# A change to a kernel

A Trainium2 kernel in Tile for eight cores. Each change is traced through the code before it is run; then its result is given, and at the end why.

## The inputs

From the reference program:

~~~python
D_MODEL = 1024
BATCH = 1
SEQ = 256
DEPTH = 2
N_MIXERS = 2
N_POOL_GROUPS = 4
POOL_GROUP = D_MODEL // N_POOL_GROUPS
POOL_WINDOWS = (2, 4, 8, 16)
N_HEADS = 16
QK_NOPE = 64
QK_ROPE = 32
V_HEAD = 64
Q_LORA = D_MODEL // 4
KV_LORA = D_MODEL // 8
ROPE_THETA = 10000.0
D_FF = 11 * D_MODEL // 4
Q_BLOCK = 128
EPS = 1e-6
N_MOD = 9
N_POOL_LAYERS = (DEPTH + 1) // 2
N_MLA_LAYERS = DEPTH // 2
ATTN_SCALE = (QK_NOPE + QK_ROPE) ** -0.5
kernel_name = "hybrid_pool_mla_macaron_encoder"
_drawn_inputs = setup_float32
def setup_float32(seed: int = 0) -> dict:
    key = jax.random.key(0)
    ks = jax.random.split(key, 20)
    n = jax.random.normal
    f32 = jnp.float32
    return {
        "x": n(ks[0], (BATCH, SEQ, D_MODEL), f32),
        "c": n(ks[1], (BATCH, D_MODEL), f32),
        "ada_w": n(ks[2], (DEPTH, D_MODEL, N_MOD * D_MODEL), f32) * (0.5 * D_MODEL ** -0.5),
        "ada_b": n(ks[3], (DEPTH, N_MOD * D_MODEL), f32) * 0.01,
        "norm_g": 1.0 + 0.05 * n(ks[4], (DEPTH, 6, D_MODEL), f32),
        "ffn_w_in": n(ks[5], (DEPTH, 2, D_MODEL, 2 * D_FF), f32) * D_MODEL ** -0.5,
        "ffn_w_out": n(ks[6], (DEPTH, 2, D_FF, D_MODEL), f32) * D_FF ** -0.5,
        "pool_w": n(ks[7], (N_POOL_LAYERS, N_POOL_GROUPS, POOL_GROUP, POOL_GROUP), f32) * POOL_GROUP ** -0.5,
        "pool_b": n(ks[8], (N_POOL_LAYERS, N_POOL_GROUPS, POOL_GROUP), f32) * 0.01,
        "pool_scale": 1.0 + 0.05 * n(ks[9], (N_POOL_LAYERS, D_MODEL), f32),
        "mla_w_in": n(ks[10], (N_MLA_LAYERS, D_MODEL, Q_LORA + KV_LORA + QK_ROPE), f32) * D_MODEL ** -0.5,
        "mla_q_norm": 1.0 + 0.05 * n(ks[11], (N_MLA_LAYERS, Q_LORA), f32),
        "mla_kv_norm": 1.0 + 0.05 * n(ks[12], (N_MLA_LAYERS, KV_LORA), f32),
        "mla_w_uq": n(ks[13], (N_MLA_LAYERS, Q_LORA, N_HEADS, QK_NOPE + QK_ROPE), f32) * Q_LORA ** -0.5,
        "mla_w_uk": n(ks[14], (N_MLA_LAYERS, KV_LORA, N_HEADS, QK_NOPE), f32) * KV_LORA ** -0.5,
        "mla_w_uv": n(ks[15], (N_MLA_LAYERS, KV_LORA, N_HEADS, V_HEAD), f32) * KV_LORA ** -0.5,
        "mla_w_o": n(ks[16], (N_MLA_LAYERS, N_HEADS * V_HEAD, D_MODEL), f32) * (N_HEADS * V_HEAD) ** -0.5,
    }
def setup_float32(seed=0):
    import zlib
    import numpy as np
    out = dict(_drawn_inputs(seed))
    spreads = {}
    factors = {'pool_b': 4.215, 'mla_q_norm': 5.6}
    for name, (base, spread) in spreads.items():
        noise = np.random.default_rng([zlib.crc32(name.encode()), seed]).standard_normal(out[name].shape)
        drawn = base * np.exp(spread * noise) if base else spread * noise
        out[name] = __import__('jax').numpy.asarray(drawn.astype(out[name].dtype))
    for name, factor in factors.items():
        out[name] = (out[name] * factor).astype(out[name].dtype)
    return out
def setup_inputs():
    return {k: jnp.asarray(v).astype(jnp.bfloat16) for k, v in setup_float32(0).items()}
~~~

## The kernel

This version passes the check below.

~~~python
import math
import numpy as np
from concourse import mybir
import concourse.bass as bass
from concourse.masks import make_identity
ALU = mybir.AluOpType
AF = mybir.ActivationFunctionType
BF = mybir.dt.bfloat16
F32 = mybir.dt.float32
P = 128
NS = 2
TT = 256 // NS
T = TT // 8
HALO = 8
WIN = T + 2 * HALO
NCH = TT + 2 * HALO
NT = NS * T
DFF = 352
FT = ((0, 128), (128, 128), (256, 96))
POOL_WINDOWS = (2, 4, 8, 16)
SCALE = float((64 + 32) ** -0.5)
EPS = 1e-6
SET_LE = "natural_log_exp_and_others"
def input_shard_spec():
    return {"ffn_w_out": (None, None, ("core_a", "core_b", "hbm"), None)}
def _tables():
    inv = 1.0 / (10000.0 ** (np.arange(0, 32, 2, dtype=np.float32) / 32.0))
    ang = np.arange(256, dtype=np.float32)[:, None] * inv[None, :].astype(np.float32)
    cos, sin = np.cos(ang).astype(np.float32), np.sin(ang).astype(np.float32)
    ncol = 2 * NT + NS * 4 * T + NS * WIN
    tab = np.zeros((8, P, ncol), np.float32)
    for r in range(8):
        toks = np.concatenate([s * TT + r * T + np.arange(T) for s in range(NS)])
        c = cos[toks].T
        sn = sin[toks].T
        tab[r, :, 0:NT] = np.tile(np.concatenate([c, c], 0), (4, 1))
        tab[r, :, NT:2 * NT] = np.tile(np.concatenate([-sn, sn], 0), (4, 1))
        o = 2 * NT
        for s in range(NS):
            t = s * TT + r * T + np.arange(T)
            for w in POOL_WINDOWS:
                hi = np.clip(t + w // 2, 0, 256)
                lo = np.clip(t - w // 2, 0, 256)
                tab[r, :, o:o + T] = (1.0 / (hi - lo).astype(np.float32))[None, :]
                o += T
        for s in range(NS):
            t = s * TT + r * T - HALO + np.arange(WIN)
            tab[r, :, o:o + WIN] = ((t >= 0) & (t < 256)).astype(np.float32)[None, :]
            o += WIN
    return tab.reshape(8 * P, ncol)
def bc(ap, dim, n):
    a = ap.unsqueeze(dim)
    shape = list(a.shape)
    shape[dim] = n
    return a.broadcast_to(shape)
PE, ACT, DVE = "PE", "ACT", "DVE"
GAP = {PE: 200, ACT: 150, DVE: 130}
class Thread:
    def __init__(self, gen, ready):
        self.gen, self.ready, self.want, self.done = gen, ready, None, False
class Driver:
    def __init__(self, warm=None):
        self.free = {PE: 0.0, ACT: 0.0, DVE: 0.0}
        self.warm = warm
    def run(self, gens):
        threads = [Thread(g, 0.0) for g in gens]
        joins = {}
        def advance(i, th):
            while True:
                try:
                    w = th.gen.send(th.last) if getattr(th, "last", None) is not None else next(th.gen)
                except StopIteration:
                    th.done = True
                    return
                th.last = None
                if isinstance(w, (int, float)):
                    th.ready += w
                elif isinstance(w, tuple):
                    th.want = w
                    return
                elif isinstance(w, Thread):
                    th.want = w
                    return
                else:
                    t = Thread(w, th.ready)
                    threads.insert(threads.index(th) + 1, t)
                    advance(0, t)
                    th.last = t
        for th in list(threads):
            advance(0, th)
        while True:
            for th in list(threads):
                while not th.done and isinstance(th.want, Thread) and th.want.done:
                    th.ready = max(th.ready, th.want.ready)
                    advance(0, th)
            live = [th for th in threads if not th.done and not isinstance(th.want, Thread)]
            if not live:
                break
            th = min(live, key=lambda q: (max(q.ready, self.free[q.want[0]]) + (q.want[3] if len(q.want) > 3 else 0)))
            e, ns = th.want[0], th.want[1]
            start = max(th.ready, self.free[e])
            if e == PE and self.warm:
                idle = start - self.free[e]
                self.warm(int(max(0.0, idle - 100) * 0.65 / 131))
            self.free[e] = start + ns
            th.ready = start + (ns + GAP[e] if len(th.want) == 2 or th.want[2] else 0)
            advance(0, th)
def kernel(tc, ins, outs):
    nc = tc.nc
    groups = [list(range(8))]
    pid = nc.sync.partition_id()
    tab_np = _tables()
    NTAB = tab_np.shape[1]
    tab_d = nc.inline_tensor(tab_np)
    with (
        tc.sbuf_pool(name="cst", bufs=1) as cst,
        tc.sbuf_pool(name="wk", bufs=1) as wk,
        tc.psum_pool(name="pg", bufs=5) as pg,
        tc.psum_pool(name="pt", bufs=2) as pt,
        tc.psum_pool(name="pw", bufs=1) as pwm,
    ):
        py = pg
        mod_r = [cst.tile([P, 8, 3], F32, name=f"modr{i}") for i in range(6)]
        NPC = 2
        CPP = 8 // NPC
        rv, hall = {}, {}
        for f in range(4):
            w = WIN if f == 0 else T
            for s in range(NS):
                for q in range(NPC):
                    rv[f, s, q] = cst.tile([P, 8, CPP, w], BF, name=f"rv{f}{s}{q}")
                if f > 0:
                    hall[f, s] = cst.tile([P, 8, 8, T], BF, name=f"hall{f}{s}")
        h0 = cst.tile([P, 8, 256 + 2 * HALO], BF, name="h0", tag="h0")
        h0v = [h0[:, :, HALO + s * TT:HALO + (s + 1) * TT] for s in range(NS)]
        ckr = cst.tile([P, 2, 8, NT], BF, name="ckr")
        oall = [[nc.dram_tensor(f"oall{i}", [8, T, 512], BF) for i in range(2)], [cst.tile([T, 8, 512], BF, name=f"oall1{i}") for i in range(2)]]
        shared = [t[:] if not isinstance(t, bass.AP) else t for t in [*mod_r, *rv.values(), *hall.values(), *h0v, ckr, *sum(oall, [])]]
        with tc.collective(replica_groups=groups, shared_outs=shared, sems=len(shared)) as cc, tc.manual_schedule():
            sems = iter(cc.sems)
            def gather(out, in_, pat):
                s = next(sems)
                inc = cc.remote_dma_broadcast_einops(out, in_, remote_sem=s, repeat=pat)
                cc.wait_inc(s, inc, acquire=[out])
            def alltoall(out, in_, pat):
                s = next(sems)
                inc = cc.remote_dma_broadcast_einops(out, in_, remote_sem=s, rearrange=pat)
                cc.wait_inc(s, inc, acquire=[out])
            def load(out, in_, gate=None):
                d = nc.sync.dma_start(out=out, in_=in_)
                if gate is not None:
                    tc.add_manual_dep(d.ins, gate.ins.name, mybir.DependencyInfo(mybir.DependencyClass.Sync, mybir.DependencyReason.DATA), reason="pace the loads")
            queue = []
            def later(cost, out, in_):
                queue.append((cost, out, in_))
            plan = {"f0": (3, 6), "h1": (1, 2), "f1": (3, 3), "h2": (3, 2), "f2": (3, 4)}
            def pump(n, gate):
                for _ in range(n):
                    _, out, in_ = queue.pop(0)
                    load(out, in_, gate)
                    gate = None
            cin = cst.tile([27, P], BF, name="cin")
            load(cin[0:8, :], ins["c"][0].rearrange("(k p) -> k p", p=P))
            w2_0 = cst.tile([P, 3, 1024], BF, name="w2_0", tag="w2_0")
            for t in range(2):
                load(w2_0[:, t, :], ins["ffn_w_out"][0, 0, t * P:(t + 1) * P, :])
            xd = ins["x"][0]
            x_in = cst.tile([NT, 1024], BF, name="x_in")
            load(x_in[:], xd.rearrange("(s t) f -> s t f", s=NS)[:, bass.ds(pid * T, T), :])
            ada = [cst.tile([P, 8, 384], BF, name=f"ada{i}", tag=f"ada{i % 3}") for i in range(6)]
            def load_ada(i, fn=later):
                l, sub = i // 3, i % 3
                src = ins["ada_w"][l, :, bass.ds(pid * 384 + sub * 3072, 384)].rearrange("(k p) f -> p k f", p=P)
                fn(2383, ada[i][:], src)
            def now(cost, out, in_):
                load(out, in_)
            load_ada(0, now)
            gin = cst.tile([96, P], BF, name="gin")
            load(gin[:], ins["norm_g"].rearrange("l n (k p) -> (l n k) p", p=P))
            bin_ = [cst.tile([72, P], BF, name=f"bin{l}") for l in range(2)]
            for l in range(2):
                load(bin_[l][:], ins["ada_b"][l].rearrange("(k p) -> k p", p=P))
            tab = cst.tile([P, NTAB], F32, name="tab")
            x_halo = cst.tile([NS * 2 * HALO, 1024], BF, name="x_halo")
            def load_small(gate):
                load(tab[:], tab_d[bass.ds(pid * P, P), :], gate)
                near = xd[bass.ds(pid * T + T, HALO), :]
                near = bass.AP(near.tensor, near.offset, [[(TT - HALO - T) * 1024, 2], [1024, HALO], [1, 1024]])
                load(x_halo[0:2 * HALO, :], near)
                load(x_halo[2 * HALO:3 * HALO, :], xd[bass.ds((pid * T + 256 - HALO) % 256, HALO), :])
                load(x_halo[3 * HALO:4 * HALO, :], xd[bass.ds((pid * T + TT + T) % 256, HALO), :])
            nc.gpsimd.dma_start(out=cin[8:16, :], in_=ins["pool_b"][0].rearrange("g (k p) -> (g k) p", p=P))
            nc.gpsimd.dma_start(out=cin[16:24, :], in_=ins["pool_scale"][0].rearrange("(k p) -> k p", p=P))
            nc.gpsimd.dma_start(out=cin[24:26, :], in_=ins["mla_q_norm"][0].rearrange("(k p) -> k p", p=P))
            nc.gpsimd.dma_start(out=cin[26:27, :], in_=ins["mla_kv_norm"][0].rearrange("(k p) -> k p", p=P))
            w1 = [cst.tile([P, 8, 2, DFF], BF, name=f"w1_{f}", tag=f"w1_{f % 2}") for f in range(4)]
            w2 = [w2_0] + [cst.tile([P, 3, 1024], BF, name=f"w2_{f}", tag=f"w2_{f % 2}") for f in range(1, 4)]
            def load_w1(f, g, fn=later):
                l, i = f // 2, f % 2
                src = ins["ffn_w_in"][l, i, :, bass.ds(pid * DFF + g * 2816, DFF)].rearrange("(k p) f -> p k f", p=P)
                for k in (0, 4):
                    fn(1093, w1[f][:, k:k + 4, g, :], src[:, k:k + 4, :])
            def load_w2(f, fn=later):
                l, i = f // 2, f % 2
                for t, (o, m) in enumerate(FT):
                    if f == 0 and t < 2:
                        continue
                    fn(800, w2[f][0:m, t, :], ins["ffn_w_out"][l, i, o:o + m, :])
            load_w1(0, 0)
            pump(2, None)
            load_w1(0, 1)
            load_w2(0)
            load_ada(1)
            load_ada(2)
            pw = cst.tile([P, 4, 2, 256], BF, name="pw", tag="pw")
            later(1589, pw[:], ins["pool_w"][0].rearrange("g (k p) d -> p g k d", p=P))
            load_w1(1, 0)
            load_w1(1, 1)
            load_w2(1)
            win = cst.tile([P, 8, 416], BF, name="win")
            wuq = cst.tile([P, 2, 16, 96], BF, name="wuq")
            wuk = cst.tile([P, 16, 64], BF, name="wuk")
            wuv = cst.tile([P, 16, 64], BF, name="wuv")
            wo = cst.tile([P, 8, 1024], BF, name="wo")
            load_ada(3)
            load_w1(2, 0)
            load_w1(2, 1)
            load_w2(2)
            for k in (0, 4):
                later(1291, win[:, k:k + 4, :], ins["mla_w_in"][0].rearrange("(k p) f -> p k f", p=P)[:, k:k + 4, :])
            for k in range(2):
                later(1192, wuq[:, k, :, :], ins["mla_w_uq"][0].rearrange("(k p) h n -> p k h n", p=P)[:, k, :, :])
            load_ada(4)
            later(794, wuk[:], ins["mla_w_uk"][0])
            later(794, wuv[:], ins["mla_w_uv"][0])
            load_ada(5)
            for k in range(8):
                later(794, wo[:, k:k + 1, :], ins["mla_w_o"][0].rearrange("(k p) f -> p k f", p=P)[:, k:k + 1, :])
            load_w1(3, 0)
            load_w1(3, 1)
            load_w2(3)
            ident = cst.tile([P, P], BF, name="ident")
            make_identity(nc, ident[:])
            wz = cst.tile([P, 512], BF, name="wz")
            nc.vector.memset(wz[:], 0.0)
            ones = {}
            for n in (1024, 256, 128):
                ones[n] = cst.tile([P, P], BF, name=f"ones{n}")
                nc.vector.memset(ones[n][:], 1.0 / n)
            eps = cst.tile([P, 1], F32, name="eps")
            nc.vector.memset(eps[:], EPS)
            one = cst.tile([P, 1], F32, name="one")
            nc.vector.memset(one[:], 1.0)
            nc.gpsimd.memset(h0[:, :, 0:HALO], 0.0)
            nc.gpsimd.memset(h0[:, :, HALO + 256:], 0.0)
            nc.scalar.preload_act_table_set(SET_LE)
            def warm(n):
                if n > 0:
                    ps = pwm.tile([P, 256], F32, name="ps_w", tag="w")
                    for _ in range(n):
                        nc.tensor.matmul(ps[:], lhsT=wz[:, 0:P], rhs=wz[:, 0:256], start=True, stop=True)
            prm = cst.tile([P, 268], F32, name="prm")
            C0, G0, B0 = 0, 28, 124
            ps = pt.tile([P, 8], BF, name="ps_c", tag="t")
            nc.tensor.transpose(ps[:], cin[0:8, :], ident[0:8, 0:8])
            cT = cst.tile([P, 8], BF, name="cT")
            cf32 = cst.tile([P, 8], F32, name="cf32")
            nc.scalar.activation(cf32[:], ps[:], AF.Exp, scale=-1.0)
            nc.scalar.activation(cf32[:], cf32[:], AF.Ln, bias=one[:])
            nc.scalar.activation(cf32[:], cf32[:], AF.Exp, scale=-1.0)
            nc.vector.tensor_tensor(out=cT[:], in0=cf32[:], in1=ps[:], op=ALU.mult)
            pool_s = prm[:, 16:24]
            qn_g, kv_g = prm[:, 24:26], prm[:, 26:27]
            def norm_g(l, n):
                return prm[:, G0 + (l * 6 + n) * 8:G0 + (l * 6 + n) * 8 + 8]
            def mod_send(i):
                ps = pt.tile([P, 3], F32, name="ps_mod", tag="t")
                for b in range(3):
                    for k in range(8):
                        nc.tensor.matmul(ps[:, b:b + 1], lhsT=ada[i][:, k, b * P:(b + 1) * P], rhs=cT[:, k:k + 1], start=(k == 0), stop=(k == 7))
                loc = cst.tile([P, 3], F32, name=f"modl{i}")
                d = nc.vector.tensor_copy(out=loc[:], in_=ps[:])
                gather(mod_r[i][:], loc[:], "R p f -> S p R f")
                return d
            def mod_steps(i, delay, pen=300):
                yield delay
                yield PE, 620, True, pen
                mod_send(i)
                yield 1500
                yield DVE, 450, True, 200
                mod_use(i)()
            mods = {}
            def mod_use(i, eng=None):
                eng = eng or nc.vector
                l, sub = i // 3, i % 3
                m = cst.tile([P, 24], F32, name=f"mod{i}")
                o = B0 + 72 * l + 24 * sub
                eng.tensor_tensor(out=m[:], in0=mod_r[i][:].rearrange("p r f -> p (r f)"), in1=prm[:, o:o + 24], op=ALU.add)
                a = cst.tile([P, 8], F32 if i else BF, name=f"moda{i}")
                eng.scalar_tensor_tensor(out=a[:], in0=m[:, 8:16], scalar=1.0, in1=norm_g(l, 2 * sub), op0=ALU.add, op1=ALU.mult)
                b = cst.tile([P, 8], BF, name=f"modb{i}")
                eng.tensor_copy(out=b[:], in_=m[:, 0:8])
                cf = cst.tile([P, 8], F32, name=f"modc{i}")
                mods[i] = (a, b, cf)
                def later_part():
                    eng.scalar_tensor_tensor(out=cf[:], in0=m[:, 16:24], scalar=1.0, in1=norm_g(l, 2 * sub + 1), op0=ALU.add, op1=ALU.mult)
                    if sub != 1:
                        eng.tensor_scalar(out=cf[:], in0=cf[:], scalar1=0.5, scalar2=None, op0=ALU.mult)
                return later_part
            MASK0 = 2 * NT + NS * 4 * T
            xw = cst.tile([P, 8, NS, WIN], F32, name="xw")
            xs = [xw[:, :, s, :] for s in range(NS)]
            xo = [xw[:, :, s, HALO:HALO + T] for s in range(NS)]
            ps_x = py.tile([P, 8, NT], BF, name="ps_x", tag="g")
            for j in range(8):
                nc.tensor.transpose(ps_x[:, j, :], x_in[:, j * P:(j + 1) * P], ident[0:NT, 0:NT])
            warm(3)
            sqx = cst.tile([P, 8, NT], BF, name="sqx")
            nc.scalar.activation(sqx[:], ps_x[:], AF.Square)
            ps = pt.tile([P, NT], F32, name="ps_x2", tag="t")
            for k in range(8):
                nc.tensor.matmul(ps[:], lhsT=ones[1024][:], rhs=sqx[:, k, :], start=(k == 0), stop=(k == 7))
            rx = cst.tile([P, NT], F32, name="rx")
            nc.scalar.activation(rx[:], ps[:], AF.Ln, bias=eps[:])
            nc.scalar.activation(rx[:], rx[:], AF.Exp, scale=-0.5)
            xr = cst.tile([P, 8, NT], BF, name="xr")
            nc.vector.tensor_tensor(out=xr[:], in0=ps_x[:], in1=bc(rx[:], 1, 8), op=ALU.mult)
            for s in range(NS):
                nc.scalar.copy(xo[s], ps_x[:, :, s * T:(s + 1) * T])
            g0 = mod_send(0)
            pump(1, g0)
            ps = pg.tile([P, 240], BF, name="ps_prm", tag="g")
            nc.tensor.transpose(ps[:, 0:96], gin[:], ident[0:96, 0:96])
            for l in range(2):
                nc.tensor.transpose(ps[:, 96 + 72 * l:168 + 72 * l], bin_[l][:], ident[0:72, 0:72])
            warm(12)
            nc.vector.tensor_copy(out=prm[:, 28:268], in_=ps[:])
            rest0 = mod_use(0)
            ab0 = mods[0][0]
            hbs = []
            for s in range(NS):
                hb = cst.tile([P, 8, T], BF, name=f"hb0{s}")
                nc.vector.tensor_tensor(out=hb[:], in0=xr[:, :, s * T:(s + 1) * T], in1=bc(ab0[:], 2, T), op=ALU.mult)
                d = nc.vector.tensor_tensor(out=hb[:], in0=hb[:], in1=bc(mods[0][1][:], 2, T), op=ALU.add)
                hbs.append(hb)
            for s, hb in enumerate(hbs):
                gather(h0v[s].rearrange("p c (R t) -> p c R t", R=8), hb[:], "R p c t -> S p c R t")
            pump(1, d)
            load_small(None)
            pump(2, None)
            rest0()
            warm(8)
            def late_setup():
                yield 3500
                ps = pt.tile([P, 28], BF, name="ps_prm2", tag="t")
                yield PE, 60
                nc.tensor.transpose(ps[:, 0:27], cin[:], ident[0:27, 0:27])
                yield DVE, 93
                nc.vector.tensor_copy(out=prm[:, 0:27], in_=ps[:, 0:27])
                yield PE, 300
                ps = pt.tile([P, 8, 4, HALO], BF, name="ps_h", tag="t")
                for j in range(8):
                    nc.tensor.transpose(ps[:, j, :, :].rearrange("p a t -> p (a t)"), x_halo[:, j * P:(j + 1) * P], ident[0:NT, 0:NT])
                for s in range(NS):
                    for a in range(2):
                        yield DVE, 135
                        lo = a * (HALO + T)
                        m = tab[:, MASK0 + s * WIN + lo:MASK0 + s * WIN + lo + HALO]
                        nc.vector.tensor_tensor(out=xw[:, :, s, lo:lo + HALO], in0=ps[:, :, (2, 0, 1, 3)[2 * s + a], :], in1=bc(m, 1, 8), op=ALU.mult)
                nc.gpsimd.tensor_copy(out=rcb[:].rearrange("p s g t -> p (s g t)"), in_=tab[:, 2 * NT:MASK0])
                nc.gpsimd.tensor_copy(out=pbb[:], in_=bc(prm[:, 8:16], 2, T))
                nc.gpsimd.tensor_tensor(out=s2[:], in0=pool_s, in1=pool_s, op=ALU.mult)
                nc.gpsimd.tensor_tensor(out=wones[:], in0=bc(s2[:], 2, P), in1=bc(ones[1024][:], 1, 8), op=ALU.mult)
            rcb = cst.tile([P, NS, 4, T], BF, name="rcb")
            pbb = cst.tile([P, 8, T], BF, name="pbb")
            wones = cst.tile([P, 8, P], BF, name="wones")
            s2 = cst.tile([P, 8], F32, name="s2_")
            def ffn_steps(f, s, pumps=(0, 0)):
                n = NCH if f == 0 else TT
                w = WIN if f == 0 else T
                act = wk.tile([P, 3, n], BF, name="act", tag=f"act{s}")
                def silu(m, ps, sg, e):
                    yield ACT, 160
                    nc.scalar.activation(e[0:m, :], ps[0:m, :], AF.Exp, scale=-1.0)
                    yield ACT, 300
                    nc.scalar.activation(e[0:m, :], e[0:m, :], AF.Ln, bias=one[0:m, :])
                    yield ACT, 210
                    nc.scalar.activation(sg[0:m, :], e[0:m, :], AF.Exp, scale=-1.0)
                def keep(m, ps, gs):
                    yield 290
                    yield DVE, 200
                    nc.vector.tensor_copy(out=gs[0:m, :], in_=ps[0:m, :])
                def gated(t, m, ps, sg, th, gs, tg):
                    yield tg
                    yield DVE, 205
                    nc.vector.tensor_tensor(out=gs[0:m, :], in0=ps[0:m, :], in1=gs[0:m, :], op=ALU.mult)
                    yield th
                    yield DVE, 135
                    nc.vector.tensor_tensor(out=act[0:m, t, :], in0=gs[0:m, :], in1=sg[0:m, :], op=ALU.mult)
                def ups(ps, t, o, m, g, k0):
                    for k in range(k0, k0 + 4):
                        rhs = h0[:, k, s * TT:s * TT + NCH] if f == 0 else hall[f, s][:, :, k, :]
                        nc.tensor.matmul(ps[0:m, :], lhsT=w1[f][:, k, g, o:o + m], rhs=rhs, start=(k == 0), stop=(k == 7))
                ths = []
                for t, (o, m) in enumerate(FT):
                    for g in range(2):
                        for k0 in (0, 4):
                            yield PE, 4 * n * 0.51, False, 150
                            if k0 == 0:
                                ps = pg.tile([P, n], F32, name="ps_g", tag="g")
                            ups(ps, t, o, m, g, k0)
                            yield 4 * n * 0.51
                        if g == 0:
                            sg = wk.tile([P, n], BF, name="sg", tag=f"sg{s}{t % 2}")
                            gs = wk.tile([P, n], BF, name="gs", tag=f"gs{s}{t % 2}")
                            e = wk.tile([P, n], F32, name="e", tag=f"e{s}{t % 2}")
                            th = yield silu(m, ps, sg, e)
                            tg = yield keep(m, ps, gs)
                    ths.append((yield gated(t, m, ps, sg, th, gs, tg)))
                for th in ths:
                    yield th
                ev = []
                def evac(q, c, nc_, ps, ys, on_act):
                    yield (ACT, 52 + 0.833 * nc_ * 8 * w) if on_act else (DVE, 67 + 133 * nc_ * w // 16)
                    src = ps[:]
                    if f == 0:
                        src = bass.AP(src.tensor, src.offset, [list(src.ap[0]), [n, nc_], [T, 8], [1, w]])
                    else:
                        src = src.rearrange("p c (s t) -> p c s t", t=T)
                    dst = ys[:, :, c:c + nc_, :].rearrange("p s c t -> p c s t")
                    last[q] = nc.scalar.copy(dst, src) if on_act else nc.vector.tensor_copy(out=dst, in_=src)
                last = {}
                def send(q, ys, ths):
                    for th in ths:
                        yield th
                    alltoall(rv[f, s, q][:], ys[:], "R p S c t -> S p R c t")
                    if pumps[q]:
                        pump(pumps[q], last[q])
                    yield 1250 if w == T else 1600
                snd = []
                for q in range(NPC):
                    ys = wk.tile([P, 8, CPP, w], BF, name="ys", tag=f"ys{s}{q}")
                    ev = []
                    for c, nc_, on_act in ((0, 2, q == 1), (2, 1, True), (3, 1, False)):
                        yield PE, 3 * nc_ * n * 0.51, False
                        ps = pg.tile([P, nc_, n], F32, name="ps_y", tag="g")
                        for u in range(nc_):
                            j = q * CPP + c + u
                            for t, (o, m) in enumerate(FT):
                                nc.tensor.matmul(ps[:, u, :], lhsT=w2[f][0:m, t, j * P:(j + 1) * P], rhs=act[0:m, t, :], start=(t == 0), stop=(t == 2))
                        yield 3 * nc_ * n * 0.51
                        ev.append((yield evac(q, c, nc_, ps, ys, on_act)))
                    snd.append((yield send(q, ys, ev)))
                return snd
            def mean_sq(sq, w, tag, lhs=None):
                yield PE, 230
                ps = pt.tile([P, w], F32, name="ps_q", tag="t")
                for k in range(8):
                    nc.tensor.matmul(ps[:], lhsT=lhs[:, k, :] if lhs is not None else ones[1024][:], rhs=sq[:, k, :], start=(k == 0), stop=(k == 7))
                yield ACT, 170
                l = wk.tile([P, w], F32, name="ls", tag=f"ls{tag}")
                nc.scalar.activation(l[:], ps[:], AF.Ln, bias=eps[:])
                yield ACT, 120
                r = wk.tile([P, w], BF, name="rs", tag=f"rs{tag}")
                nc.scalar.activation(r[:], l[:], AF.Exp, scale=-0.5)
                return r
            def ysum(f, s, snd):
                w = WIN if f == 0 else T
                ps = None
                for q in range(NPC):
                    yield snd[q]
                    yield PE, 8 * max(26, CPP * w * 0.51)
                    if ps is None:
                        ps = pt.tile([P, 8, w], F32, name="ps_s", tag="t")
                    for r in range(8):
                        nc.tensor.matmul(ps[:, q * CPP:(q + 1) * CPP, :], lhsT=ident[:], rhs=rv[f, s, q][:, r, :, :], start=(r == 0), stop=(r == 7))
                return ps[:]
            def dve(w, half):
                return 67 + 8 * w / (1.92 if half else 0.96)
            def residual(i, s, y, x, w, out=None, cf=None, lhs=None):
                cf = cf or mods[i][2]
                yield ACT, 52 + 6.67 * w, False
                sq = wk.tile([P, 8, w], BF, name="sq", tag=f"sqy{s}{w}")
                nc.scalar.activation(sq[:], y, AF.Square)
                yield DVE, dve(w, False), False
                t = wk.tile([P, 8, w], BF, name="t1", tag=f"t1{s}{w}")
                nc.vector.tensor_tensor(out=t[:], in0=y, in1=bc(cf[:], 2, w), op=ALU.mult)
                yield 52 + 6.67 * w + 150
                r = yield from mean_sq(sq, w, f"y{s}{w}", lhs)
                yield DVE, dve(w, True)
                nc.vector.tensor_tensor(out=t[:], in0=t[:], in1=bc(r[:], 1, 8), op=ALU.mult)
                yield DVE, dve(w, False)
                nc.vector.tensor_tensor(out=x if out is None else out, in0=x, in1=t[:], op=ALU.add)
            def prenorm(i, s, x, w, out, bm=None):
                a, b, _ = mods[i]
                yield ACT, 94 + 6.67 * w, False
                sq = wk.tile([P, 8, w], BF, name="sq", tag=f"sqx{s}{w}")
                nc.scalar.activation(sq[:], x, AF.Square)
                yield DVE, dve(w, False), False
                t = wk.tile([P, 8, w], BF, name="t2", tag=f"t2{s}{w}")
                nc.vector.tensor_tensor(out=t[:], in0=x, in1=bc(a[:], 2, w), op=ALU.mult)
                yield 94 + 6.67 * w + 150
                r = yield from mean_sq(sq, w, f"x{s}{w}")
                yield DVE, dve(w, True)
                nc.vector.tensor_tensor(out=t[:], in0=t[:], in1=bc(r[:], 1, 8), op=ALU.mult)
                yield DVE, dve(w, True)
                return nc.vector.tensor_tensor(out=out, in0=t[:], in1=bc(b[:], 2, w) if bm is None else bm, op=ALU.add)
            def send_h(i, f, s, n):
                hb = wk.tile([P, 8, T], BF, name="hb", tag=f"hb{s}")
                d = yield from prenorm(i, s, xo[s], T, hb[:])
                gather(hall[f, s][:], hb[:], "R p c t -> S p R c t")
                if n:
                    pump(n, d)
                yield 1600
            def pool(s, h):
                H = HALO
                tot = wk.tile([P, 8, T], BF, name="tot", tag=f"tot{s}")
                def add(out, a, b):
                    nc.vector.tensor_tensor(out=out, in0=a, in1=b, op=ALU.add)
                yield DVE, 170
                s1 = wk.tile([P, 6, WIN], BF, name="s1", tag=f"s1{s}")
                add(s1[:, :, 1:WIN], h[:, 2:8, 0:WIN - 1], h[:, 2:8, 1:WIN])
                add(tot[:, 0:2, :], h[:, 0:2, H - 1:H - 1 + T], h[:, 0:2, H:H + T])
                yield DVE, 160
                s2 = wk.tile([P, 4, WIN], BF, name="s2", tag=f"s2{s}")
                add(s2[:, :, 2:WIN - 1], s1[:, 2:6, 1:WIN - 2], s1[:, 2:6, 3:WIN])
                add(tot[:, 2:4, :], s1[:, 0:2, H - 1:H - 1 + T], s1[:, 0:2, H + 1:H + 1 + T])
                yield DVE, 160
                s3 = wk.tile([P, 2, WIN], BF, name="s3", tag=f"s3{s}")
                add(s3[:, :, 4:WIN - 3], s2[:, 2:4, 2:WIN - 5], s2[:, 2:4, 6:WIN - 1])
                add(tot[:, 4:6, :], s2[:, 0:2, H - 2:H - 2 + T], s2[:, 0:2, H + 2:H + 2 + T])
                yield DVE, 100
                add(tot[:, 6:8, :], s3[:, :, H - 4:H - 4 + T], s3[:, :, H + 4:H + 4 + T])
                yield DVE, 135
                nc.vector.tensor_tensor(out=tot[:].rearrange("p (g k) t -> p g k t", k=2), in0=tot[:].rearrange("p (g k) t -> p g k t", k=2), in1=bc(rcb[:, s, :, :], 2, 2), op=ALU.mult)
                yield DVE, 135
                nc.vector.tensor_tensor(out=tot[:], in0=tot[:], in1=h[:, :, H:H + T], op=ALU.subtract)
                yield PE, 16 * 27 + 60
                ps = py.tile([P, 8, T], F32, name="ps_p", tag="g")
                nc.tensor.matmul(ps[:].rearrange("p c t -> p (c t)"), lhsT=ident[:], rhs=pbb[:].rearrange("p c t -> p (c t)"), start=True, stop=False)
                for g in range(4):
                    for do in range(2):
                        j = 2 * g + do
                        for k in range(2):
                            nc.tensor.matmul(ps[:, j, :], lhsT=pw[:, g, k, do * P:(do + 1) * P], rhs=tot[:, 2 * g + k, :], start=False, stop=(k == 1 and j == 7))
                return ps[:]
            hm = cst.tile([P, 8, NT], BF, name="hm")
            cfp = cst.tile([P, 8], F32, name="cfp")
            bms = {}
            setup = []
            krw = cst.tile([P, 8, 2, 4, 32], BF, name="krw")
            bd = cst.tile([P, 4, 4, NT], BF, name="bd")
            nc.gpsimd.memset(bd[:], 0.0)
            wukT = cst.tile([P, 8, P], BF, name="wukT")
            late = {}
            def prep_k():
                nc.gpsimd.tensor_copy(out=krw[:, :, 0, :, :], in_=bc(win[:, :, 384:416], 2, 4))
                nc.gpsimd.tensor_copy(out=krw[:, :, 1, :, 0:16], in_=bc(win[:, :, 400:416], 2, 4))
                nc.gpsimd.tensor_copy(out=krw[:, :, 1, :, 16:32], in_=bc(win[:, :, 384:400], 2, 4))
            def prep_q():
                wqn = late["wqn"] = cst.tile([P, 2, 16, 64], BF, name="wqn", tag="h0")
                wqr = late["wqr"] = cst.tile([P, 2, 2, 2, 8, 32], BF, name="wqr", tag="pw")
                nc.gpsimd.tensor_copy(out=wqn[:], in_=wuq[:, :, :, 0:64])
                for k in range(2):
                    for v, parts in enumerate((((0, 32, 64),), ((0, 16, 80), (16, 32, 64)))):
                        for lo, hi, o in parts:
                            nc.gpsimd.tensor_copy(out=wqr[:, k, v, :, :, lo:hi].rearrange("p b a r -> p a b r"), in_=wuq[:, k, :, o:o + hi - lo].rearrange("p (a b) r -> p a b r", b=2))
            def prep_uk():
                yield 3500
                yield PE, 460
                ps = pt.tile([P, 8, P], BF, name="ps_wuk", tag="t")
                for j in range(8):
                    nc.tensor.transpose(ps[:, j, :], wuk[:, 2 * j:2 * j + 2, :].rearrange("p h n -> p (h n)"), ident[:])
                for a in (0, 4):
                    yield DVE, 600, True, 300
                    nc.vector.tensor_copy(out=wukT[:, a:a + 4, :], in_=ps[:, a:a + 4, :])
            def stream0(s):
                if s == 1:
                    yield 1500
                    setup.append((yield late_setup()))
                    setup.append((yield mod_steps(1, 2700, 100)))
                    setup.append((yield mod_steps(2, 10500, 200)))
                snd = yield from ffn_steps(0, s, (0, plan["f0"][s]))
                y = yield from ysum(0, s, snd)
                yield setup[0]
                yield from residual(0, s, y, xs[s], WIN)
                yield setup[1]
                if s == 0:
                    nc.gpsimd.tensor_tensor(out=cfp[:], in0=mods[1][2][:], in1=pool_s, op=ALU.mult)
                    for u in range(NS):
                        bms[u] = cst.tile([P, 8, WIN], BF, name=f"bm{u}")
                        nc.gpsimd.tensor_tensor(out=bms[u][:], in0=bc(mods[1][1][:], 2, WIN), in1=bc(tab[:, MASK0 + u * WIN:MASK0 + (u + 1) * WIN], 1, 8), op=ALU.mult)
                h = wk.tile([P, 8, WIN], BF, name="hp", tag=f"hp{s}")
                yield from prenorm(1, s, xs[s], WIN, h[:], bm=bms[s][:])
                y = yield from pool(s, h)
                yield from residual(1, s, y, xo[s], T, cf=cfp, lhs=wones)
                yield setup[2]
                yield from send_h(2, 1, s, plan["h1"][s])
                if s == 0:
                    setup.append((yield mod_steps(3, 2000)))
                snd = yield from ffn_steps(1, s, (0, plan["f1"][s]))
                y = yield from ysum(1, s, snd)
                yield from residual(2, s, y, xo[s], T)
                yield setup[3]
                yield from send_h(3, 2, s, plan["h2"][s])
                if s == 1:
                    prep_k()
                    prep_q()
                    yield prep_uk()
                    setup.append((yield mod_steps(4, 3500)))
                snd = yield from ffn_steps(2, s, (0, plan["f2"][s]))
                if s == 1:
                    setup.append((yield mod_steps(5, 2500)))
                y = yield from ysum(2, s, snd)
                yield from residual(3, s, y, xo[s], T)
                yield setup[4]
                yield from prenorm(4, s, xo[s], T, hm[:, :, s * T:(s + 1) * T])
            drv = Driver(warm)
            drv.run([stream0(s) for s in range(NS)])
            cosT, sinT = tab[:, 0:NT], tab[:, NT:2 * NT]
            lsc = cst.tile([P, 1], F32, name="lsc")
            nc.gpsimd.memset(lsc[:], math.log(SCALE))
            ql = cst.tile([P, 16, NT], BF, name="ql")
            ckk = cst.tile([P, 2, P], BF, name="ckk")
            pay = cst.tile([P, 2, NT], BF, name="pay")
            ol = cst.tile([P, 16, NT], BF, name="ol")
            ob = cst.tile([P, 8, NT], BF, name="ob")
            box = {}
            def attn_kv(ps_c, ps_k):
                yield ACT, 80, False
                sq = wk.tile([P, NT], BF, name="sq", tag="sqkv")
                nc.scalar.activation(sq[:], ps_c[:], AF.Square)
                k1 = wk.tile([P, 2, NT], F32, name="k1")
                yield DVE, 102, False
                nc.vector.tensor_tensor(out=k1[:, 0, :], in0=ps_k[:, 0, :], in1=cosT, op=ALU.mult)
                yield DVE, 102, False
                nc.vector.tensor_tensor(out=k1[:, 1, :], in0=ps_k[:, 1, :], in1=sinT, op=ALU.mult)
                yield 220
                yield PE, 30
                ps = pt.tile([P, NT], F32, name="ps_q", tag="t")
                nc.tensor.matmul(ps[:], lhsT=ones[128][:], rhs=sq[:], start=True, stop=True)
                yield DVE, 102, False
                nc.vector.tensor_tensor(out=pay[:, 1, :], in0=k1[:, 0, :], in1=k1[:, 1, :], op=ALU.add)
                yield ACT, 171
                r = wk.tile([P, NT], F32, name="rs", tag="rskv")
                nc.scalar.activation(r[:], ps[:], AF.Ln, bias=eps[:])
                yield ACT, 120
                nc.scalar.activation(r[:], r[:], AF.Exp, scale=-0.5)
                yield DVE, 163
                d = nc.vector.scalar_tensor_tensor(out=pay[:, 0, :], in0=ps_c[:], scalar=kv_g, in1=r[:], op0=ALU.mult, op1=ALU.mult)
                gather(ckr[:], pay[:], "R p c t -> S p c R t")
                pump(len(queue), d)
                yield 1350
                yield PE, 110
                ps = pt.tile([P, 2, P], BF, name="ps_ck", tag="t")
                for kt in range(2):
                    nc.tensor.transpose(ps[:, kt, :], ckr[:, 0, 4 * kt:4 * kt + 4, :].rearrange("p a b -> p (a b)"), ident[:])
                yield ACT, 264, False
                nc.scalar.copy(ckk[:], ps[:])
            def attn_rq(ps_q):
                yield ACT, 105
                sq = wk.tile([P, 2, NT], BF, name="sq", tag="sqq")
                nc.scalar.activation(sq[:], ps_q[:], AF.Square)
                yield PE, 55
                ps = pt.tile([P, NT], F32, name="ps_q", tag="t")
                for k in range(2):
                    nc.tensor.matmul(ps[:], lhsT=ones[256][:], rhs=sq[:, k, :], start=(k == 0), stop=(k == 1))
                yield ACT, 171
                r = box["rq"] = wk.tile([P, NT], F32, name="rs", tag="rsq")
                nc.scalar.activation(r[:], ps[:], AF.Ln, bias=eps[:])
                yield ACT, 120
                nc.scalar.activation(r[:], r[:], AF.Exp, bias=lsc[:], scale=-0.5)
                cs = box["cs"] = wk.tile([P, 2, NT], F32, name="cs")
                yield DVE, 200
                nc.vector.tensor_tensor(out=cs[:], in0=tab[:, 0:2 * NT].rearrange("p (a t) -> p a t", a=2), in1=bc(r[:], 1, 2), op=ALU.mult)
            def attn_rope(ps_qr):
                q1 = wk.tile([P, 2, 4, NT], BF, name="q1")
                for v in range(2):
                    yield DVE, 202
                    nc.vector.tensor_tensor(out=q1[:, v, :, :], in0=ps_qr[:, v, :, :], in1=bc(box["cs"][:, v, :], 1, 4), op=ALU.mult)
                for j in range(4):
                    sl = slice(32 * j, 32 * j + 32)
                    yield DVE, 135, False
                    nc.vector.tensor_tensor(out=bd[sl, :, j, :], in0=q1[sl, 0, :, :], in1=q1[sl, 1, :, :], op=ALU.add)
                yield 270
            def attn_group(g, kv):
                yield PE, 220
                ps = pg.tile([P, 256], F32, name="ps_sc", tag="g")
                nc.tensor.matmul(ps[:], lhsT=ql[:, 4 * g:4 * g + 4, :].rearrange("p a b -> p (a b)"), rhs=ckr[:, 0, :, :], start=True, stop=False)
                nc.tensor.matmul(ps[:], lhsT=bd[:, g, :, :].rearrange("p a b -> p (a b)"), rhs=ckr[:, 1, :, :], start=False, stop=True)
                nmx = wk.tile([P, 1], F32, name="nmx", tag=f"nmx{g}")
                yield DVE, 331
                nc.vector.tensor_reduce(out=nmx[:], in_=ps[:], axis=mybir.AxisListType.X, op=ALU.max, negate=True)
                yield ACT, 450
                pn = wk.tile([P, 256], BF, name="pn", tag=f"pn{g}")
                sm = wk.tile([P, 1], F32, name="sm", tag=f"sm{g}")
                nc.scalar.activation(pn[:], ps[:], AF.Exp, bias=nmx[:], accum_out=sm[:])
                yield DVE, 75
                nc.vector.reciprocal(out=sm[:], in_=sm[:])
                yield DVE, 100
                dg = wk.tile([P, P], BF, name="dg", tag=f"dg{g}")
                nc.vector.tensor_scalar(out=dg[:], in0=ident[:], scalar1=sm[:], scalar2=None, op0=ALU.mult)
                yield PE, 115
                pst = py.tile([P, 2, P], F32, name="ps_pt", tag="g")
                for kt in range(2):
                    nc.tensor.matmul(pst[:, kt, :], lhsT=pn[:, kt * P:(kt + 1) * P], rhs=dg[:], start=True, stop=True)
                pT = wk.tile([P, 2, P], BF, name="pT", tag=f"pT{g}")
                yield ACT, 264
                nc.scalar.copy(pT[:], pst[:])
                yield kv
                yield PE, 115
                pso = pt.tile([P, 4, NT], F32, name="ps_ol", tag="t")
                for kt in range(2):
                    nc.tensor.matmul(pso[:].rearrange("p a b -> p (a b)"), lhsT=ckk[:, kt, :], rhs=pT[:, kt, :], start=(kt == 0), stop=(kt == 1))
                yield DVE, 202
                nc.vector.tensor_copy(out=ol[:, 4 * g:4 * g + 4, :], in_=pso[:])
                yield PE, 110
                if "pso" not in box:
                    box["pso"] = pg.tile([P, 8, NT], F32, name="ps_o", tag="g")
                for i in range(4 * g, 4 * g + 4):
                    j, par = i % 8, i // 8
                    nc.tensor.matmul(box["pso"][64 * par:64 * par + 64, j, :], lhsT=wuv[:, 2 * j + par, :], rhs=ol[:, i, :], start=True, stop=True)
            def attention():
                yield PE, 24 * 27, False
                ps_c = pg.tile([P, NT], F32, name="ps_c", tag="g")
                ps_k = pg.tile([P, 2, NT], F32, name="ps_k", tag="g")
                for o in range(3):
                    for k in range(8):
                        w = win[:, k, 256:384] if o == 0 else krw[:, k, o - 1, :, :].rearrange("p a b -> p (a b)")
                        nc.tensor.matmul(ps_c[:] if o == 0 else ps_k[:, o - 1, :], lhsT=w, rhs=hm[:, k, :], start=(k == 0), stop=(k == 7))
                yield 24 * 27
                kv = yield attn_kv(ps_c, ps_k)
                yield PE, 16 * 27
                ps_q = pg.tile([P, 2, NT], F32, name="ps_lq", tag="g")
                for o in range(2):
                    for k in range(8):
                        nc.tensor.matmul(ps_q[:, o, :], lhsT=win[:, k, o * P:(o + 1) * P], rhs=hm[:, k, :], start=(k == 0), stop=(k == 7))
                cq = wk.tile([P, 2, NT], BF, name="cq")
                yield DVE, 135
                nc.vector.tensor_tensor(out=cq[:], in0=ps_q[:], in1=bc(qn_g, 2, NT), op=ALU.mult)
                rq = yield attn_rq(ps_q)
                yield PE, 16 * 27
                ps_qn = py.tile([P, 8, NT], F32, name="ps_qn", tag="g")
                for j in range(8):
                    for k in range(2):
                        nc.tensor.matmul(ps_qn[:, j, :], lhsT=late["wqn"][:, k, 2 * j:2 * j + 2, :].rearrange("p a b -> p (a b)"), rhs=cq[:, k, :], start=(k == 0), stop=(k == 1))
                yield PE, 16 * 27, False
                ps_qr = pg.tile([P, 2, 4, NT], F32, name="ps_qr", tag="g")
                for v in range(2):
                    for g in range(4):
                        for k in range(2):
                            nc.tensor.matmul(ps_qr[:, v, g, :], lhsT=late["wqr"][:, k, v, g // 2, 4 * (g % 2):4 * (g % 2) + 4, :].rearrange("p a b -> p (a b)"), rhs=cq[:, k, :], start=(k == 0), stop=(k == 1))
                yield rq
                yield DVE, 335
                qn = wk.tile([P, 8, NT], BF, name="qn")
                nc.vector.tensor_tensor(out=qn[:], in0=ps_qn[:], in1=bc(box["rq"][:], 1, 8), op=ALU.mult)
                rope = yield attn_rope(ps_qr)
                for par in range(2):
                    yield PE, 8 * 27, False
                    ps_ql = (py, pg)[par].tile([P, 8, NT], F32, name="ps_ql", tag="g")
                    sl = slice(64 * par, 64 * par + 64)
                    for j in range(8):
                        nc.tensor.matmul(ps_ql[:, j, :], lhsT=wukT[sl, j, :], rhs=qn[sl, j, :], start=True, stop=True)
                    yield 8 * 27 + GAP[PE]
                    yield ACT, 264, False
                    nc.scalar.copy(ql[:, 8 * par:8 * par + 8, :], ps_ql[:])
                yield 264
                yield rope
                ths = []
                for g in (0, 2, 1, 3):
                    ths.append((yield attn_group(g, kv)))
                ps_ym = box["ym"] = py.tile([P, 8, NT], F32, name="ps_ym", tag="g")
                for h in range(2):
                    yield ths[2 * h]
                    yield ths[2 * h + 1]
                    yield DVE, 200
                    nc.vector.tensor_copy(out=ob[:, 4 * h:4 * h + 4, :], in_=box["pso"][:, 4 * h:4 * h + 4, :])
                    yield PE, 32 * 27
                    if h == 0:
                        nc.tensor.matmul(ps_ym[:].rearrange("p a b -> p (a b)"), lhsT=wz[:, 0:P], rhs=wz[:, 0:256], start=True, stop=False)
                    for j in range(8):
                        for k in range(4 * h, 4 * h + 4):
                            nc.tensor.matmul(ps_ym[:, j, :], lhsT=wo[:, k, j * P:(j + 1) * P], rhs=ob[:, k, :], start=False, stop=(h == 1 and j == 7 and k == 7))
            drv = Driver(warm)
            drv.run([attention()])
            ps_ym = box["ym"]
            def stream1(s):
                yield from residual(4, s, ps_ym[:, :, s * T:(s + 1) * T], xo[s], T)
                yield from send_h(5, 3, s, 0)
                snd = box[f"snd{s}"] = yield from ffn_steps(3, s)
                xb = wk.tile([P, 8, T], BF, name="xb", tag=f"xb{s}")
                y = yield from ysum(3, s, snd)
                yield from residual(5, s, y, xo[s], T, out=xb[:])
                if s == 0:
                    while "snd1" not in box:
                        yield ACT, 0, True, 300
                    for th in box["snd1"]:
                        yield th
                for i in range(2):
                    yield PE, 200, False
                    ps = (py, pt)[i].tile([T, 4, P], BF, name="ps_out", tag="gt"[i])
                    for j in range(4):
                        nc.tensor.transpose(ps[:, j, :], xb[:, 4 * i + j, :], ident[:])
                    yield 300
                    ot = wk.tile([T, 512], BF, name="ot", tag=f"ot{s}{i}")
                    yield (DVE, 331, False) if i == 0 else (ACT, 478, False)
                    if i == 0:
                        nc.vector.tensor_copy(out=ot[:], in_=ps[:].rearrange("p a b -> p (a b)"))
                    else:
                        nc.scalar.copy(ot[:], ps[:].rearrange("p a b -> p (a b)"))
                    gather(oall[s][i][:], ot[:], "R p f -> S R p f" if s == 0 else "R p f -> S p R f")
                for i in range(2):
                    nc.sync.dma_start(out=outs[0][0, s * TT:(s + 1) * TT, i * 512:(i + 1) * 512].rearrange("(r t) f -> r t f" if s == 0 else "(r t) f -> t r f", t=T), in_=oall[s][i][:])
            drv = Driver(warm)
            drv.run([stream1(s) for s in range(NS)])
~~~

## The check

Each version is built for the chip and then run in the instruction-level simulator with its race detector on. The run must end, and the outputs must be finite and agree with the reference within bounds. A version can fail by a data race, a semaphore race, a deadlock, NaN or inf, wrong values, a read of memory that it has not written, or a refusal by the build. The simulator fills memory that was never written with NaN and refuses most reads of bytes that still belong to an earlier tile. Tile gives a tile its slot at its first write; tiles of one tag take their slots in the order in which the code first writes them, while other ready work may be reordered; a deadlock over slots is found when the kernel is built. The race detector takes semaphore waits and drains, with what follows from them, as order. Queue order serves between TensorE's matmuls and transposes, except in the row-tile case below; on another engine it does not order a compute instruction's write after an earlier compute instruction's read, whatever the distance. It also counts as data races, when nothing orders them, two engines on one PSUM bank and 32-partition quadrant, reads included; two matmuls from different row tiles of one tiling mode into one bank and quadrant; and two Pool instructions in which different Q7 cores both read or both write the same 16 partitions, the cores being counted from each operand's start partition. A wait on an engine's compute instruction covers its earlier compute instructions. Most reads of SBUF or PSUM bytes last written under another tensor's name are refused, padding included.

## Change 1, to the kernel above

~~~diff
--- before.py
+++ after.py
@@ -153,7 +153,7 @@
             queue = []
             def later(cost, out, in_):
                 queue.append((cost, out, in_))
-            plan = {"f0": (3, 6), "h1": (1, 2), "f1": (3, 3), "h2": (3, 2), "f2": (3, 4)}
+            plan = {"f0": (3, 6), "h1": (3, 0), "f1": (4, 4), "h2": (0, 0), "f2": (4, 5)}
             def pump(n, gate):
                 for _ in range(n):
                     _, out, in_ = queue.pop(0)
@@ -351,14 +351,13 @@
             rest0()
             warm(8)
             def late_setup():
-                yield 3500
                 ps = pt.tile([P, 28], BF, name="ps_prm2", tag="t")
                 yield PE, 60
                 nc.tensor.transpose(ps[:, 0:27], cin[:], ident[0:27, 0:27])
                 yield DVE, 93
                 nc.vector.tensor_copy(out=prm[:, 0:27], in_=ps[:, 0:27])
                 yield PE, 300
-                ps = pt.tile([P, 8, 4, HALO], BF, name="ps_h", tag="t")
+                ps = pg.tile([P, 8, 4, HALO], BF, name="ps_h", tag="g")
                 for j in range(8):
                     nc.tensor.transpose(ps[:, j, :, :].rearrange("p a t -> p (a t)"), x_halo[:, j * P:(j + 1) * P], ident[0:NT, 0:NT])
                 for s in range(NS):
@@ -565,8 +564,15 @@
                     for v, parts in enumerate((((0, 32, 64),), ((0, 16, 80), (16, 32, 64)))):
                         for lo, hi, o in parts:
                             nc.gpsimd.tensor_copy(out=wqr[:, k, v, :, :, lo:hi].rearrange("p b a r -> p a b r"), in_=wuq[:, k, :, o:o + hi - lo].rearrange("p (a b) r -> p a b r", b=2))
+            def prep_pool():
+                yield 3000
+                yield DVE, 0, True, 0
+                prep_k()
+                yield 5500
+                yield DVE, 0, True, 0
+                prep_q()
             def prep_uk():
-                yield 3500
+                yield 6000
                 yield PE, 460
                 ps = pt.tile([P, 8, P], BF, name="ps_wuk", tag="t")
                 for j in range(8):
@@ -604,13 +610,12 @@
                 yield setup[3]
                 yield from send_h(3, 2, s, plan["h2"][s])
                 if s == 1:
-                    prep_k()
-                    prep_q()
+                    yield prep_pool()
                     yield prep_uk()
                     setup.append((yield mod_steps(4, 3500)))
                 snd = yield from ffn_steps(2, s, (0, plan["f2"][s]))
                 if s == 1:
-                    setup.append((yield mod_steps(5, 2500)))
+                    setup.append((yield mod_steps(5, 3500)))
                 y = yield from ysum(2, s, snd)
                 yield from residual(3, s, y, xo[s], T)
                 yield setup[4]
~~~

### Trace

1. The hunks, in order.
 - `plan`: `h1` (1, 2) to (3, 0), `f1` (3, 3) to (4, 4), `h2` (3, 2) to (0, 0), `f2` (3, 4) to (4, 5). This moves the trace position of weight loads popped from `queue`.
 - `late_setup`: `yield 3500` is removed, and `ps_h` moves from `pt` tag "t" (2 slots) to `pg` tag "g" (5 slots).
 - New `prep_pool`: `prep_k` and `prep_q` run on Pool from a thread with delays of 3000 and 5500. The `prep_uk` delay goes from 3500 to 6000 (`pt` tile `ps_wuk`).
 - `stream0`: spawns `prep_pool` in place of the two direct calls. The `mod_steps(5, ...)` delay goes from 2500 to 3500.

2. Queue numbering, after `pump(2, None)` takes w1(0,0): w1(0,1) 1-2, w2(0) 3, ada1 4, ada2 5, pw 6, w1(1) 7-10, w2(1) 11-13, ada3 14, w1(2) 15-18, w2(2) 19-21, win 22-23, wuq 24-25, ada4 26, wuk 27, wuv 28, ada5 29, wo 30-37, w1(3) 38-41, w2(3) 42-44. The three early pumps reach 4. `f0` gives 7, then 13. New `h1`: 16, 16. `f1`: 20, 24. `h2`: 24. `f2`: 28, 33. The other 11 leave by `pump(len(queue), d)` in `attn_kv`, so nothing is popped from an empty list or left behind.

3. Is each load traced before its reader? The driver's order must be estimated from its costs.
 - FFN 1 needs 7-13. Both `f0` pumps precede it.
 - ada3 (14) goes at stream 0's `h1`. `mod_steps(3, 2000)` is spawned after that.
 - FFN 2's w1 (15-18): the `f1` pump of stream 0 reaches 20 before its own `ysum`.
 - FFN 2's last w2 piece (21) comes only at stream 1's `f1` pump. This is a dependence across streams.

4. The lag between the streams. In f0, `ups` takes 294 ns per chunk, 12 chunks. On ties the earlier thread in the list wins, so stream 0 keeps PE and ends near 3900. Stream 1 gets one chunk, then `mod_send(1)` (620) and stream 0's down phase (1763) go first, since down groups carry no penalty. Stream 1's down phase ends near 13400 against about 6600, a lag of about 6000. Later joins (`setup[1]`, `setup[2]`, `setup[3]`) finish before stream 0 arrives, so they do not close it. Item 21 goes near stream 0's FFN 2 start a, while its reader, the down matmul, comes near a+4000. It closes.

5. The withheld `h2` pumps: is ada4 (26) loaded before `mod_send(4)` reads it? `f2` stream 0 pumps 25-28 once its q=1 evacuations are traced: 3133 for ups, about 860 for the gating tail, 1568 for down, about 500 for evacuation, so near a+6200. `mod_steps(4, 3500)` starts at stream 1's FFN 2, about a+6000, plus 3500, so near a+9500. The load comes first by some 3000. `prep_uk` reads wuk (27) no earlier than a+12000, and `prep_q` reads wuq k=1 (25) near a+14500. Both close.

6. `prep_k` reads win (22-23), already popped at stream 1's `f1`, ahead of its `h2`. ada5 (29) is popped in stream 1's `f2` send, some hundreds of ns after `ffn_steps` returns. `mod_steps(5, 3500)` comes 3500 after that return. It closes.

7. Slots reused by the loads. w1_2 (tag w1_0) is first written by stream 0's `h1` pump, after both f0 FFNs were traced. w2_2 likewise follows w2_0's readers, and ada4 follows `mod_send(1)`. `prep_q` writes wqn in h0's slot and wqr in pw's slot, after every f0 and pool read. Pool's wait for wuq depends on a load gated by an earlier evacuation, so there is no cycle. `Driver.run` ends only when no thread is live, so `late["wqn"]` exists before `attention` reads it, though nobody joins `prep_pool`.

8. `late_setup` now starts at 1500. `cin`, `x_halo` and `tab` are all issued before the driver runs, so the readers wait on real writes. An early PE wait for `x_halo` costs time only: those loads depend on DVE work traced before.

9. Does `ps_h` overfill the five `pg` slots? Its transposes fall near 2148 and its fourth DVE read near 3523. In that span `pg` holds `ps_h`, the t=1 g=1 tile (read near 2783), and the t=2 tiles written near 2742 and 3330. That is three live at most. The tile is 512 bytes per partition in one bank, and the eight transposes write everything the four reads take. It closes, and `pt` is relieved.

10. `ps_wuk` moves in `pt`, which has two slots. With τ counted from stream 1's FFN 2, its transposes land near τ+6300 after the down phase, and its two DVE copies near τ+7000 and τ+7700 to 8000. Near τ+7150 both stream 0's `prenorm(4)` `mean_sq` tile and stream 1's `ps_s` are first written. Could three live tiles deadlock?
 - If `ps_q` comes first, ACT's `Ln` frees it without needing later PE work.
 - If `ps_s` comes first, `ps_q` must wait for `ps_wuk`, because `ps_s` also needs the q=1 matmuls behind it. The copies then have to precede any DVE instruction that needs `r` from `ps_q`. That multiply falls near τ+8435, after the second copy. The order is a wait and not a cycle, with a margin of some hundreds of ns in estimated times.

11. Engine legality. The moved Pool copies touch SBUF only (`win`, `wuq`, `krw`, wqn, wqr), in keeping with the Trainium skill's PSUM page, which bars GpSimd from PSUM. Their operands span all 128 partitions from 0, so each core stays on its own partitions. `yield DVE, 0, True, 0` emits no instruction.

12. Weighing. No load follows its reader and no semaphore code changes. The riskiest new accesses are `mod_send(4)` on ada4, closed by the `f2` pump of 25-28 some 3000 earlier, and the `ps_wuk` slot, closed by its copies preceding the multiply by `r`. The remaining risk is a slot deadlock if the estimated order is off. A pass is the forecast.

Verdict before the run: it passes the check (chance of passing: 75 in 100).

### Result

The version passed the check.

## Why change 1 passed

A near version read memory that it had not written, or went out of bounds:

~~~text
concourse.bass_interp.WorkerFailure: Worker process crashed during simulation: 1 (exit code 1), 2 (exit code 1), 3 (exit code 1), 4 (exit code 1), 5 (exit code 1), 6 (exit code 1), 7 (exit code 1), 8 (exit code 1)
Worker 1 raised RuntimeError: Attempt to read data for sbuf tensor wuq_186 (id: 61) accessed memory that's partially uninitialized
(The other workers' errors are in this exception's `raised`, and on stderr.)
~~~

From that version to this one:

~~~diff
--- before.py
+++ after.py
@@ -567,6 +567,8 @@
             def prep_pool():
                 yield 3000
+                yield DVE, 0, True, 0
                 prep_k()
-                yield 2000
+                yield 5500
+                yield DVE, 0, True, 0
                 prep_q()
             def prep_uk():
~~~

The place most easily broken is `prep_q`, which reads `wuq[:, k, ...]` for both k. Those two pieces sit at queue positions 24 and 25. Under the new `plan`, f0, h1, f1 and h2 carry the queue to 24 in all, so the k=1 half is traced only by stream 0's f2 pump of 4 (25 to 28), in `send` after the last evacuation of FFN 2.

Tile takes dependencies from the order in which the code issues instructions: a read issued before its load gets no wait and finds unwritten bytes. The rule comes from the language's dependency tracking, and the message shows it.

The near version had `yield 2000` before `prep_q()` and no DVE yields. A bare number only adds to `th.ready`; `advance` keeps looping, so both calls ran at once when `prep_pool` was spawned, before stream 1's FFN 2 and, by that run, before the f2 pump. Its message, `wuq_186` "partially uninitialized", fits: k=0 loaded, k=1 not (the half is inferred).

In this version `yield DVE, 0, True, 0` is a tuple, so `advance` returns and the thread is resumed only when the driver's clock picks it. With 3000 and `yield 5500` before the second one, `prep_q` falls after the pump. `win`, at 22 and 23, was already loaded.

On a chip. No chip run of this version is shown, and a pass in the simulator leaves that open.

The trace in hindsight. Step 5 decided it, placing `prep_q`'s read of wuq k=1 near a+14500, after the f2 pump. It never says why the delay takes effect: step 11 dismisses the tuple yield as one that "emits no instruction", true, yet that yield is what parks the thread.

Step 2's recount holds: 4, 7, 13, 16, 16, 20, 24, 24, 28, 33, leaving 11. No step that the forecast rests on is plainly false, but step 4 subtracts loosely: its two end times, 13400 and 6600, lie 6800 apart, not about 6000. The clock times in steps 4, 5, 9 and 10 are estimates, not run separately.

The result settles the doubts over the `ps_wuk` slot and the load order for this build.

To carry over. When a helper's instructions move into a generator thread of such a driver, check that a yield that really parks it stands before each call, and that every load the helper reads is issued earlier.
